# A change to a kernel

A Trainium2 kernel in raw Bass. Each change is traced through the code before it is run; then its result is given, and at the end why.

## The inputs

From the reference program:

~~~python
D_MODEL = 1024
BATCH = 1
SEQ = 256
DEPTH = 2
N_A_LAYERS = DEPTH // 2
N_B_LAYERS = DEPTH - N_A_LAYERS
N_DENSE_LAYERS = (DEPTH + 1) // 2
N_MOE_LAYERS = DEPTH // 2
MLA_HEADS = 8
MLA_NOPE = 64
MLA_ROPE = 32
MLA_V = 64
MLA_QK = MLA_NOPE + MLA_ROPE
MLA_Q_LORA = 384
MLA_KV_LORA = 256
ROPE_BASE = 10000.0
SB_HEADS = 16
SB_KV_HEADS = 4
SB_GROUP = SB_HEADS // SB_KV_HEADS
SB_HEAD_DIM = 64
D_FF = 2816
N_EXPERTS = 8
TOP_K = 2
D_FF_EXPERT = 2816
PLE_DIM = 256
Q_BLOCK = 128
EPS = 1e-6
kernel_name = "yoco_mla_stickbreaking_moe_ple"
~~~

The reference program's inputs, by name, type and shape:

~~~text
x: float32 [1, 256, 1024]
p: float32 [2, 1, 256, 256]
positions: int32 [1, 256]
norm_attn_a: float32 [1, 1024]
w_a_in: float32 [1, 1024, 672]
norm_q_lat: float32 [1, 384]
norm_kv_lat: float32 [1, 256]
w_q_up: float32 [1, 384, 768]
w_kv_up: float32 [1, 256, 1024]
qk_norm_q: float32 [1, 96]
qk_norm_k: float32 [1, 96]
w_a_out: float32 [1, 512, 1024]
norm_kv_shared: float32 [1024]
w_kv_shared: float32 [1024, 512]
norm_attn_b: float32 [1, 1024]
w_q_b: float32 [1, 1024, 1024]
w_o_b: float32 [1, 1024, 1024]
norm_ffn: float32 [2, 1024]
w_ffn_gu: float32 [1, 1024, 5632]
w_ffn_down: float32 [1, 2816, 1024]
w_router: float32 [1, 1024, 8]
w_exp_gu: float32 [1, 8, 1024, 5632]
w_exp_down: float32 [1, 8, 2816, 1024]
norm_ple: float32 [2, 1024]
w_ple_gate: float32 [2, 1024, 1024]
w_ple_up: float32 [2, 256, 1024]
~~~

## The kernel

This version passes the check below. Parts that the changes do not touch are left out, as marked.

~~~python
from contextlib import ExitStack
import math
import numpy as np
import concourse.bass as bass
from concourse import mybir
F32 = mybir.dt.float32
F32R = mybir.dt.float32r
I32 = mybir.dt.int32
ALU = mybir.AluOpType
ACT = mybir.ActivationFunctionType
AX = mybir.AxisListType
P = 128
D = 1024
T = 256
NT = T // P
KD = D // P
EPS = 1e-6
HA, NOPE, ROPE, VD = 8, 64, 32, 64
HALF = ROPE // 2
QK = NOPE + ROPE
# ... lines 21 to 23 left out
HB, G, HD = 16, 4, 64
FF = 2816
GW = 256
NG = FF // GW
# ... lines 28 to 34 stand in the diff
NSLOT = 11
NSPLIT = 3
NEG = -1.0e30
G_ATTN_A, G_FFN, G_PLE, G_KVS, G_ATTN_B, G_LAT = 0, 8, 24, 40, 48, 56
NGAIN = G_LAT + NLAT
def ring_plan():
    order = [("a_in", u) for u in range(3)] + [("q_up", 0), ("q_up", 1), ("kv_up", 0)]
    order += [("a_out", u) for u in range(2)]
    def swiglu(gu, down):
        units = []
        for g in range(NG):
            units += [(gu, 2 * g), (gu, 2 * g + 1)]
# ... lines 47 to 56 left out
def expert_plan():
    def gu(g):
        return [("gu", g, k) for k in range(KD)]
    def down(g):
        return [("down", g, u) for u in range(GROUPS[g][1] // 2)]
    lead = gu(0) + gu(1)
    rest = down(0) + gu(2) + down(1)
    body = rest + gu(0) + down(2) + gu(1)
    alone = rest + down(2)
    place = {("lead", "gu", 0, k): (2048 * (k + 1)) % (8 * 2048) for k in range(KD)}
    place.update({("lead", "gu", 1, k): 1024 * 17 + 2048 * k for k in range(KD)})
    for kind in ("body", "alone"):
# ... lines 69 to 81 left out
def build(nc, a, out):
    order, tail, FRONT = ring_plan()
    LEAD, BODY, ALONE, home, place_free = expert_plan()
# ... lines 85 to 88 left out
    def sb(name, shape, dt=F32, stack=None):
        return (stack or es).enter_context(nc.sbuf_tensor(name, shape, dt))
    def sem(name):
        return es.enter_context(nc.semaphore(name))
    ps = es.enter_context(nc.psum_tensor("ps", [P, 8, 512], F32))
    h = sb("h", [P, NT, D])
    hs = sb("hs", [P, NT, D])
    hnT = sb("hnT", [P, KD, T])
    junk = sb("junk", [P, D])
    ident = sb("ident", [P, P])
    lower = sb("lower", [P, P])
    before = sb("before", [P, P])
# ... lines 101 to 106 stand in the diff
    wr = sb("wr", [P, KD, E])
    ffn_gain = sb("ffn_gain", [P, D])
    sumsq = sb("sumsq", [P, 6, NT])
    rstd = sb("rstd", [P, 6, NT])
    mean_sq = sb("mean_sq", [P, 9 * NT, HA])
    newton = sb("newton", [P, HA])
    before_experts = ExitStack()
    ring = sb("ring", [P, NSLOT, SLOT], F32, before_experts)
    ph = ExitStack()
# ... lines 116 to 130 left out
    latT = sb("latT", [P, NLAT, T], F32, ph)
    kpe = sb("kpe", [P, NT, ROPE], F32, ph)
    kpe_sq = sb("kpe_sq", [P, NT], F32, ph)
    kpe_rot = sb("kpe_rot", [P, NT, ROPE], F32, ph)
    qk = sb("qk", [P, 2, NT, HA, QK], F32, ph)
# ... lines 136 to 142 stand in the diff
    row_max = sb("row_max", [P, 4, 2, 2], F32, ph)
    neg_max = sb("neg_max", [P, 4, 2, 2], F32, ph)
    row_sum = sb("row_sum", [P, 4, 2, 2], F32, ph)
# ... lines 146 to 151 stand in the diff
    ph.close()
    ph = ExitStack()
    w_high = sb("w_high", [P, NSPLIT, SLOT], F32R, ph)
    w_low = sb("w_low", [P, NSPLIT, SLOT], F32R, ph)
    dense_parts = ExitStack()
    dn_high = sb("dn_high", [P, KD, T], F32R, dense_parts)
    dn_low = sb("dn_low", [P, KD, T], F32R, dense_parts)
    d_silu = sb("d_silu", [P, 2, T], F32, dense_parts)
    d_h = sb("d_h", [P, 2, T], F32, dense_parts)
    d_high = sb("d_high", [P, 2, T], F32R, dense_parts)
    d_low = sb("d_low", [P, 2, T], F32R, dense_parts)
    dense_parts.close()
    ph.close()
    ph = ExitStack()
# ... lines 166 to 180 left out
    route = ExitStack()
    lg = sb("lg", [P, NT, E], F32, route)
    cmp_gt = sb("cmp_gt", [P, NT, E, E], F32, route)
    cmp_eq = sb("cmp_eq", [P, NT, E, E], F32, route)
    rank = sb("rank", [P, NT, E], F32, route)
    top = sb("top", [P, NT], F32, route)
    ntop = sb("ntop", [P, NT], F32, route)
    picked = sb("picked", [P, NT, E], F32, route)
# ... lines 189 to 196 stand in the diff
    e_silu = sb("e_silu", [P, 6, P], F32, route)
    e_h = sb("e_h", [P, 6, P], F32, route)
    ehT = sb("ehT", [P, 6, P], F32, route)
    ye_high = sb("ye_high", [P, 2, 512], F32R, route)
    ye_low = sb("ye_low", [P, 2, 512], F32R, route)
    route.close()
# ... lines 203 to 206 left out
    x_in = [sem(f"x_in{t}") for t in range(NT)]
    gains_in, ffn_gain_in, qkg_in, pos_in, p_inS, wr_in = map(sem, ("gains_in", "ffn_gain_in", "qkg_in", "pos_in", "p_arrived", "wr_in"))
    landed = [sem(f"landed{i}") for i in range(EUNITS)]
    pool_chain, dve_chain, act_chain = map(sem, ("pool_chain", "dve_chain", "act_chain"))
    ident_ready, consts_ready, masks_b_ready = map(sem, ("ident_ready", "consts_ready", "masks_b_ready"))
    gains_T, gains_read, p_T, pT_done = map(sem, ("gains_T", "gains_read", "p_T", "pT_done"))
    sq_done, mean_ready, seed_ready, hs_done, hT_done, hnT_done, h_updated = map(
        sem, ("sq_done", "mean_ready", "seed_ready", "hs_done", "hT_done", "hnT_done", "h_updated"))
    angles_done, trig_done = map(sem, ("angles_done", "trig_done"))
    a_ready, lat_sq_done, lat_scaled, lat_T, latT_done = map(
        sem, ("a_ready", "lat_sq_done", "lat_scaled", "lat_T", "latT_done"))
    q_done, kv_done, kpe_copied, tab_done, q_squared, k_squared, squares_read, qk_ready = map(
        sem, ("q_done", "kv_done", "kpe_copied", "tab_done", "q_squared", "k_squared", "squares_read", "qk_ready"))
    qk_T, qT_done, kT_done, kT_high_done = map(sem, ("qk_T", "qT_done", "kT_done", "kT_high_done"))
    sc_ready, sc_read, exp_done, probs_ready, probs_T, probsT_done, oA_ready, oTA_done, a_out_ready, o_b_ready = map(
        sem, ("sc_ready", "sc_read", "exp_done", "probs_ready", "probs_T", "probsT_done", "oA_ready", "oTA_done", "a_out_ready", "o_b_ready"))
    high_done, low_done = map(sem, ("high_done", "low_done"))
    hn_ready, hn_high_done, hn_low_done = map(sem, ("hn_ready", "hn_high_done", "hn_low_done"))
    d_gu_half, d_gu_first, d_gu, d_silu_done, d_act_done, d_high_done, d_low_done, d_down, d_sum_ready = map(
        sem, ("d_gu_half", "d_gu_first", "d_gu", "d_silu_done", "d_act_done", "d_high_done", "d_low_done", "d_down", "d_sum_ready"))
    gate_ready, up_ready, sig_done = map(sem, ("gate_ready", "up_ready", "sig_done"))
# ... lines 228 to 235 stand in the diff
        sem, ("e_T", "e_T_low", "e_T_high", "e_y_low", "e_y_high", "e_scat", "e_added"))
    out_sem = sem("out_stored")
    def slot_of_unit(pos):
# ... lines 239 to 253 left out
    def arrivals(units, slot, first=0):
# ... lines 255 to 265 left out
    def expert_dma(sp_, kind, name, g, i, e):
        f0 = GROUPS[g][0]
        if name == "gu":
            w = a["w_exp_gu"][0, bass.ds(e, 1)].rearrange("e k n -> (e k) n").rearrange("(k p) (s n) -> p k s n", p=P, s=2)
            src = w[:, i, :, f0 * P:(f0 + GROUPS[g][1]) * P]
        else:
            w = a["w_exp_down"][0, bass.ds(e, 1)].rearrange("e k n -> (e k) n")
            src = rows(w, f0 + 2 * i, f0 + 2 * i + 2)
# ... lines 274 to 280 left out
    def unit_dma(sp_, name, u, pos):
# ... lines 282 to 288 left out
        if name == "ffn_gu":
            dst, src = view(pos, 4, 2 * GW), gu_rows(a["w_ffn_gu"][0], u)
# ... lines 291 to 295 left out
        dst, src = view(pos, k1 - k0, n), rows(w, k0, k1)
# ... lines 297 to 303 left out
    def bc(ap, shape):
        return ap.to_broadcast(shape)
    def banks(b0, b1):
        return ps[:, b0:b1, :].rearrange("p b n -> p (b n)")
# ... lines 308 to 317 left out
    def _(sp_):
        for t in range(NT):
            sp_.dma_start(h[:, t, :], a["x"][0, t * P:(t + 1) * P, :]).then_inc(x_in[t], 16)
# ... lines 321 to 323 left out
        )):
            sp_.dma_start(gains_raw[r0:r0 + n, :], a[w].rearrange("l (k d) -> (l k) d", d=P)).then_inc(gains_in, 16)
        sp_.dma_start(gains_raw[G_KVS:G_KVS + 8, :], a["norm_kv_shared"].rearrange("(k d) -> k d", d=P)).then_inc(gains_in, 16)
        sp_.dma_start(pos_i[:, :], a["positions"].rearrange("b (t p) -> p (b t)", p=P), allow_slow_non_contiguous=True).then_inc(pos_in, 16)
        for u in range(6):
            unit_dma(sp_, *order[u], u)
        for w, gain in enumerate((a["qk_norm_q"], a["qk_norm_k"])):
            sp_.dma_start(rope_gain[:, w, :], gain[:, NOPE:].to_broadcast([P, ROPE])).then_inc(qkg_in, 16)
            sp_.dma_start(nope_gain[0:NOPE, w:w + 1], gain[:, 0:NOPE].rearrange("o d -> d o"), allow_slow_non_contiguous=True).then_inc(qkg_in, 16)
        for i in range(2):
            sp_.dma_start(p_in[:, i], a["p"][i, 0].rearrange("(t p) c -> p t c", p=P)).then_inc(p_inS, 16)
        sp_.dma_start(ffn_gain[:, :], a["norm_ffn"][1:2, :].to_broadcast([P, D])).then_inc(ffn_gain_in, 16)
        sp_.dma_start(wr[:, :, :], a["w_router"][0].rearrange("(k p) e -> p k e", p=P)).then_inc(wr_in, 16)
        for pos in range(6, FRONT):
            if pos >= NSLOT:
                sp_.wait_ge(*raw_free(pos - NSLOT))
            unit_dma(sp_, *order[pos], pos)
        def loads(kind, units, n, e_of, free):
            for i, (name, g, u) in enumerate(units):
                c = place_free[free][i]
                if isinstance(n, int):
                    if EUNITS * n + c:
                        sp_.wait_ge(e_used, EUNITS * n + c)
                else:
                    sp_.wait_ge(e_used, n * EUNITS + c)
                expert_dma(sp_, kind, name, g, u, e_of(i))
        for k, (name, g, u) in enumerate(LEAD):
            if k < 7:
                sp_.wait_ge(*released(*order[45 + k]))
# ... lines 353 to 373 stand in the diff
        n = sp_.snap(passes)
        for i, (name, u) in enumerate(tail):
            sp_.wait_ge(e_used, n * EUNITS - (EUNITS - used_count("alone", "down", 0)))
            src = rows(a["w_ple_up"][1], 0, 2) if name == "ple_up1" else rows(a["w_ple_gate"][1], 2 * u, 2 * u + 2)
            sp_.dma_start(tail_view(i), src).then_inc(landed[i], 16)
        for t in range(NT):
            for half in range(2):
                cols = slice(half * 512, (half + 1) * 512)
                sp_.wait_ge(h_updated, 8 + 2 * t + half + 1)
                sp_.dma_start(out[0, t * P:(t + 1) * P, cols], h[:, t, cols]).then_inc(out_sem, 16)
        sp_.wait_ge(out_sem, 16 * 2 * NT)
    @block.gpsimd
    def _(pool):
        chain = [0]
        def link(ins):
            chain[0] += 1
            ins.then_inc(pool_chain, 1)
            pool.wait_ge(pool_chain, chain[0])
# ... lines 392 to 395 left out
        link(pool.affine_select(out=lower[:], in_=ones[:], compare_op=ALU.is_ge, fill=0.0, base=0,
                                pattern=[[-1, P]], channel_multiplier=1))
        link(pool.tensor_scalar(before[:], lower[:], -1.0, 1.0, ALU.mult, ALU.add))
        link(pool.memset(nope_gain[NOPE:, :], 1.0))
        link(pool.memset(maskA[:], 0.0))
        for c in (0, 2):
            link(pool.affine_select(out=maskA[:, c * P:(c + 1) * P], in_=maskA[:, c * P:(c + 1) * P],
                                    compare_op=ALU.is_ge, fill=NEG, base=0, pattern=[[-1, P]], channel_multiplier=1))
        for i in range(HALF):
            f = np.exp(np.float32(np.float32(-math.log(ROPE_BASE)) * np.float32(i) / np.float32(HALF)), dtype=np.float32)
            link(pool.memset(invf[:, i:i + 1], float(f)))
        for base in range(3):
# ... lines 408 to 413 stand in the diff
        pool.wait_ge(h_updated, 4)
        link(pool.memset(negT[:], 0.0))
        pool.affine_select(out=negT[:], in_=negT[:], compare_op=ALU.is_gt, fill=NEG, base=0,
                           pattern=[[1, P]], channel_multiplier=-1).then_inc(masks_b_ready, 1)
    @block.scalar
    def _(act):
        chain = [0]
        def link(ins):
            chain[0] += 1
            ins.then_inc(act_chain, 1)
            act.wait_ge(act_chain, chain[0])
        def load_ln_exp():
            act.preload_act_table_set("natural_log_exp_and_others")
        def rsqrt_seed(r, dst):
            act.wait_ge(mean_ready, r + 1)
            link(act.activation(dst, mean_sq[:, r, 0:dst.shape[1]], ACT.Ln))
            act.activation(dst, dst, ACT.Exp, scale=-0.5).then_inc(seed_ready, 1)
# ... lines 431 to 550 left out
        for t in range(NT):
            act.wait_ge(gate_ready, t + 1)
            act.activation(sig0[:, t, :], banks(4 + 2 * t, 6 + 2 * t), ACT.Sigmoid).then_inc(sig_done, 1)
# ... lines 554 to 558 left out
        act.copy(vB[:].rearrange("p t d -> p (t d)"), ps[:, 1, :]).then_inc(vB_done, 1)
# ... lines 560 to 584 left out
        for t in range(NT):
            act.wait_ge(top_done, t + 1)
            act.activation(gexp[:, t, :], lg[:, t, :], ACT.Exp, bias=ntop[:, t:t + 1]).then_inc(gexp_done, 1)
# ... lines 588 to 647 stand in the diff
        for t in range(NT):
            act.wait_ge(e_added, n * 2 - (1 - t))
            norm_tile(5, t)
# ... lines 651 to 656 left out
    def _(dve):
        chain = [0]
        def link(ins):
            chain[0] += 1
            ins.then_inc(dve_chain, 1)
            dve.wait_ge(dve_chain, chain[0])
# ... lines 663 to 681 left out
        def norm(k, gain, update, dst=hnT, gain2=None, signal=hnT_done, then=None, early=False):
# ... lines 683 to 693 left out
            def turned(t):
                for half in range(2):
                    f = 2 * t + half
                    dve.wait_ge(hT_done, 4 * k + f + 1)
                    src = ps[:, norm_bank(k, t) + half, :].rearrange("p (c n) -> p c n", c=4)
                    if gain is None:
                        ins = dve.tensor_copy(dst[:, 4 * half:4 * half + 4, t * P:(t + 1) * P], src)
                    for d, g in ((dst, gain), (hnT2, gain2)):
                        if g is None:
                            continue
                        gg = bc(gainT[:, g + 4 * half:g + 4 * half + 4].unsqueeze(2), [P, 4, P])
                        ins = dve.tensor_tensor(d[:, 4 * half:4 * half + 4, t * P:(t + 1) * P], src, gg, ALU.mult)
                    ins.then_inc(signal, 1)
# ... lines 707 to 874 left out
        for g in range(G):
            src = ps[HD * (g % 2):HD * (g % 2) + HD, 0, (g // 2) * T:(g // 2 + 1) * T]
# ... lines 877 to 911 left out
        for t in range(NT):
            dve.wait_ge(lg_ready, t + 1)
            link(dve.tensor_copy(lg[:, t, :], ps[:, t, 0:E]))
            dve.tensor_reduce(top[:, t:t + 1], lg[:, t, :], AX.X, ALU.max).then_inc(top_found, 1)
            other = bc(lg[:, t, :].unsqueeze(1), [P, E, E])
            own = bc(lg[:, t, :].unsqueeze(2), [P, E, E])
            dve.tensor_tensor(cmp_gt[:, t], other, own, ALU.is_gt)
            link(dve.tensor_tensor(cmp_eq[:, t], other, own, ALU.is_equal))
            dve.wait_ge(top_found, t + 1)
            dve.tensor_scalar(ntop[:, t:t + 1], top[:, t:t + 1], -1.0, None, ALU.mult).then_inc(top_done, 1)
            link(dve.tensor_tensor(cmp_eq[:, t], cmp_eq[:, t], earlier[:], ALU.mult))
            link(dve.tensor_tensor(cmp_gt[:, t], cmp_gt[:, t], cmp_eq[:, t], ALU.add))
            link(dve.tensor_reduce(rank[:, t, :], cmp_gt[:, t], AX.X, ALU.add))
            dve.tensor_scalar(picked[:, t, :], rank[:, t, :], 2.0, None, ALU.is_lt).then_inc(picked_done, 1)
        dve.wait_ge(gexp_done, NT)
        dve.wait_ge(picked_done, NT)
        link(dve.tensor_tensor(gexp[:], gexp[:], picked[:], ALU.mult))
        link(dve.tensor_reduce(gsum[:], gexp[:], AX.X, ALU.add))
# ... lines 930 to 1015 stand in the diff
            dve.wait_ge(up_ready, NT + t + 1)
            for half in range(2):
                cols = slice(half * 512, (half + 1) * 512)
                dve.wait_ge(sig_done, NT + 2 * t + half + 1)
                link(dve.tensor_tensor(sig1[:, t, cols], sig1[:, t, cols], ps[:, 2 * t + half, :], ALU.mult))
                dve.tensor_tensor(h[:, t, cols], h[:, t, cols], sig1[:, t, cols], ALU.add).then_inc(h_updated, 1)
    @block.tensor
    def _(pe):
# ... lines 1024 to 1027 left out
        pe.transpose(ps[:, 0, 0:NGAIN], gains_raw[:, :], ident[0:NGAIN, 0:NGAIN]).then_inc(gains_T, 1)
# ... lines 1029 to 1123 left out
        def outputs(j):
            pe.wait_ge(probsT_done, j + 1)
            pe.wait_ge(sc_read, 5)
            b, col = 4 + j // 2, (j % 2) * T
# ... lines 1128 to 1140 left out
        def project_tile(name, t, b0, src, nk, ready, k0=0, k1=None):
# ... lines 1142 to 1180 left out
        def d_down_part(i, g):
            pe.wait_ge(low_done, i + 1)
            wh, wl = parts(i, 2, D)
            def product(f, t, last=False):
                tok = slice(t * P, (t + 1) * P)
                for half in range(2):
                    cols = slice(half * 512, (half + 1) * 512)
                    ins = passes3(ps[:, 2 * t + half, :], d_high[:, f, tok], d_low[:, f, tok], wh[:, f, cols], wl[:, f, cols],
                                  g == 0 and f == 0, last)
                return ins
# ... lines 1191 to 1282 left out
        def heads(g):
# ... lines 1284 to 1288 left out
            for part in range(3):
                for par in range(2):
                    own = s[:, (par * 512, par * 512 + 256, 1024 + par * 256)[part]:][:, 0:256]
# ... lines 1292 to 1316 left out
        for t in range(NT):
# ... lines 1318 to 1322 left out
            ins.then_inc(lg_ready, 1)
        pe.wait_ge(consts_ready, 1)
        pe.wait_ge(picked_done, NT)
        pe.matmul(ps[:, 3, 0:E], before[:], picked[:, 0, :], start=True, stop=True)
        pe.matmul(ps[:, 3, E:2 * E], before[:], picked[:, 1, :], start=True, stop=False)
        pe.matmul(ps[:, 3, E:2 * E], ones[:], picked[:, 0, :], start=False, stop=True)
# ... lines 1329 to 1349 stand in the diff
                    pe.wait_ge(e_xg_done, n * 2 + 2)
                if k == 0 and not (g == 0 and isinstance(n, int) and n == 0):
                    pe.wait_ge(e_act_done, n * 3 + g)
                first, last = k == 0, k == KD - 1
                def part(quarter, b, f, nf, bank, c0, start):
# ... lines 1355 to 1392 stand in the diff
                    pe.wait_ge(e_T_low, n * 3 + (g + 1))
                    pe.wait_ge(e_T_high, n * 3 + (g + 1))
                end = g == 2 and u == 2
                for r in range(2):
# ... lines 1397 to 1478 stand in the diff
        for t in range(NT):
            pe.wait_ge(e_added, n * 2 - (1 - t))
            ple_up(1, tail_view(0), t)
# ... lines 1482 to 1510 left out
~~~

## The check

Each version is built for the chip and then run in the instruction-level simulator with its race detector on. The run must end, and the outputs must be finite and agree with the reference within bounds. A version can fail by a data race, a semaphore race, a deadlock, NaN or inf, wrong values, a read of memory that it has not written, or a refusal by the build. The simulator fills memory that was never written with NaN and refuses most reads of bytes that still belong to an earlier tile.

## Change 1, to the kernel above

~~~diff
--- before.py
+++ after.py
@@ -28,7 +28,9 @@
 NF = FF // P
 E = 8
 SLOTS = 96
-NB = SLOTS // 32
+TILES = (3, 3, 3, 2, 3, 3, 3, 2)
+TURN_RANK = (0, 1, 2, 6, 3, 4, 5, 7)
+PINNED = 1024.0
 GROUPS = ((0, 8), (8, 8), (16, 6))
 EUNITS = 35
 SLOT = 2048
@@ -101,6 +103,8 @@
     ones = sb("ones", [P, P])
     slot_no = sb("slot_no", [P, 3, 2 * P])
     earlier = sb("earlier", [P, E, E])
+    turn_rank = sb("turn_rank", [P, E])
+    turn_cap = sb("turn_cap", [P, E])
     gains_raw = sb("gains_raw", [NGAIN, P])
     gainT = sb("gainT", [P, NGAIN])
     pT = sb("pT", [P, 2, 2, T])
@@ -136,7 +140,6 @@
     va = sb("va", [P, NT, HA, VD], F32, ph)
     qk_sq = sb("qk_sq", [P, 2, NT, HA], F32, ph)
     qk_rstd = sb("qk_rstd", [P, 2, NT, HA], F32, ph)
-    k_squares = sb("k_squares", [P, HA * NOPE], F32, ph)
     rot = sb("rot", [P, 4, HA, HALF], F32, ph)
     qkT = sb("qkT", [QK, 2, HA, T], F32, ph)
     probs = sb("probs", [P, 4, 2, 3 * P], F32, ph)
@@ -146,6 +149,7 @@
     row_inv = sb("row_inv", [P, 4, 2, 2], F32, ph)
     numbers = ExitStack()
     slot_no_i = sb("slot_no_i", [P, 3, 2 * P], I32, numbers)
+    k_squares = sb("k_squares", [P, HA * NOPE], F32, numbers)
     numbers.close()
     probsT = sb("probsT", [P, 2, 2, 3 * P], F32, ph)
     oTA = sb("oTA", [P, 4, T], F32, ph)
@@ -189,8 +193,18 @@
     gexp = sb("gexp", [P, NT, E], F32, route)
     gsum = sb("gsum", [P, NT], F32, route)
     gate = sb("gate", [P, NT, E], F32, route)
-    slot_of = sb("slot_of", [P, NT, E + 1], F32, route)
-    counts = sb("counts", [P, E + 1], I32, route)
+    slot_of = sb("slot_of", [P, NT, E], F32, route)
+    load = sb("load", [P, E], F32, route)
+    load_rank = sb("load_rank", [P, E], F32, route)
+    hot = sb("hot", [P, E, E], F32, route)
+    hot_of = sb("hot_of", [P, NT, E, E], F32, route)
+    turn_load = sb("turn_load", [P, E], F32, route)
+    turn_no = sb("turn_no", [P, E], F32, route)
+    turn_gate = sb("turn_gate", [P, NT, E], F32, route)
+    turn_slot = sb("turn_slot", [P, NT, E], F32, route)
+    over_slot = sb("over_slot", [P, NT, E], F32, route)
+    expert_at = sb("expert_at", [P, E], I32, route)
+    excess = sb("excess", [P, E + 1], I32, route)
     pick = sb("pick", [P, NT, 2 * P], F32, route)
     pickT = sb("pickT", [P, 2, T], F32R, route)
     xg = sb("xg", [P, KD, SLOTS], F32, route)
@@ -228,8 +242,8 @@
     k_ready, v_ready, qB_ready, kTB_done, vB_done, qTB_done = map(sem, ("k_ready", "v_ready", "qB_ready", "kTB_done", "vB_done", "qTB_done"))
     z_ready, zm_done, ln_done, sp_done, sum_ready, w_done, att_done, oB_ready, oTB_done = map(
         sem, ("z_ready", "zm_done", "ln_done", "sp_done", "sum_ready", "w_done", "att_done", "oB_ready", "oTB_done"))
-    lg_ready, top_found, top_done, gexp_done, picked_done, pos_ready, route_done = map(
-        sem, ("lg_ready", "top_found", "top_done", "gexp_done", "picked_done", "pos_ready", "route_done"))
+    lg_ready, top_found, top_done, gexp_done, picked_done, pos_ready, route_done, order_done = map(
+        sem, ("lg_ready", "top_found", "top_done", "gexp_done", "picked_done", "pos_ready", "route_done", "order_done"))
     e_pick, e_pickT, e_pickT_done, e_xg, e_xg_done, e_used, e_silu_done, e_act_done = map(
         sem, ("e_pick", "e_pickT", "e_pickT_done", "e_xg", "e_xg_done", "e_used", "e_silu_done", "e_act_done"))
     e_T, e_T_low, e_T_high, e_y_low, e_y_high, e_scat, e_added = map(
@@ -353,21 +367,24 @@
             elif k == 7:
                 sp_.wait_ge(o_b_ready, NT)
             expert_dma(sp_, "lead", name, g, u, 0)
-        loads("body", BODY, 0, lambda i: 1 if BODY[i][0] == "gu" and BODY[i][1] < 2 else 0, "first")
-        for e in range(1, E - 1):
-            nxt = e + 1
-            loads("body", BODY, e, lambda i: nxt if BODY[i][0] == "gu" and BODY[i][1] < 2 else e, "body")
-        loads("alone", ALONE, E - 1, lambda i: E - 1, "end")
-        sp_.wait_ge(route_done, 1)
+        e = 0
+        for n in range(E - 1):
+            if n == 0:
+                sp_.wait_ge(order_done, 1)
+            after = sp_.value_load(expert_at[0:1, n + 1:n + 2], min_val=0, max_val=E - 1)
+            loads("body", BODY, n, lambda i: after if BODY[i][0] == "gu" and BODY[i][1] < 2 else e, "body" if n else "first")
+            e = after
+        loads("alone", ALONE, E - 1, lambda i: e, "end")
         passes = sp_.alloc_register("passes_sp")
         sp_.reg_mov(passes, E)
-        largest = sp_.value_load(counts[0:1, E:E + 1], min_val=0, max_val=T)
-        with sp_.If(largest > SLOTS):
-            with sp_.Fori(0, E) as e:
-                many = sp_.value_load(counts[0:1, bass.ds(e, 1)], min_val=0, max_val=T)
-                with sp_.If(many > SLOTS):
+        largest = sp_.value_load(excess[0:1, E:E + 1], min_val=0, max_val=T)
+        with sp_.If(largest > 0):
+            with sp_.Fori(0, E) as i:
+                more = sp_.value_load(excess[0:1, bass.ds(i, 1)], min_val=0, max_val=T)
+                with sp_.If(more > 0):
                     for base in (1, 2):
                         n = sp_.snap(passes)
+                        e = sp_.value_load(expert_at[0:1, bass.ds(i, 1)], min_val=0, max_val=E - 1)
                         loads("lead", LEAD, n, lambda i: e, "lead")
                         loads("alone", ALONE, n, lambda i: e, "alone")
                         sp_.reg_add(passes, passes, 1)
@@ -408,6 +425,11 @@
             link(pool.iota(slot_no_i[:, base, 0:P].rearrange("p (r s) -> p r s", r=2), pattern=[[0, 2], [1, 64]], base=SLOTS * base, channel_multiplier=0))
             link(pool.iota(slot_no_i[:, base, P:].rearrange("p (r s) -> p r s", r=4), pattern=[[0, 4], [1, 32]], base=SLOTS * base + 64, channel_multiplier=0))
         link(pool.tensor_copy(slot_no[:], slot_no_i[:]))
+        link(pool.memset(turn_cap[:], float(SLOTS)))
+        for i in range(E):
+            link(pool.memset(turn_rank[:, i:i + 1], float(TURN_RANK[i])))
+            if i == 0 or TILES[i] < 3:
+                link(pool.memset(turn_cap[:, i:i + 1], 32.0 * TILES[i] + (0.0 if i else PINNED)))
         link(pool.memset(earlier[:], 1.0))
         pool.affine_select(out=earlier[:], in_=earlier[:], compare_op=ALU.is_ge, fill=0.0, base=-1,
                            pattern=[[1, E], [-1, E]], channel_multiplier=0).then_inc(consts_ready, 1)
@@ -588,60 +610,63 @@
         def used(kind, name, g, n):
             c = used_count(kind, name, g)
             act.wait_ge(e_used, EUNITS * n + c if isinstance(n, int) else n * EUNITS + c)
-        def silu(g, n, kind):
+        def silu(g, n, kind, nb):
             used(kind, "gu", g, n - 1 if kind == "body" and g < 2 else n)
             if g < 2:
-                act.activation(e_silu[:].rearrange("p (b c) n -> p b (c n)", b=NB), ps[:, 0:NB, 0:256], ACT.Silu).then_inc(e_silu_done, 1)
+                act.activation(e_silu[:, 0:2 * nb].rearrange("p (b c) n -> p b (c n)", b=nb), ps[:, 0:nb, 0:256], ACT.Silu).then_inc(e_silu_done, 1)
             else:
-                act.activation(e_silu[:, 0:NB, :], ps[:, 0:NB, 0:P], ACT.Silu)
-                act.activation(e_silu[:, 3, :], ps[:, 0, 256:256 + P], ACT.Silu)
-                act.activation(e_silu[0:64, 4, :], ps[0:64, 1, 256:256 + P], ACT.Silu).then_inc(e_silu_done, 1)
-        def turned_low(g, n):
+                act.activation(e_silu[:, 0:nb, :], ps[:, 0:nb, 0:P], ACT.Silu)
+                ins = act.activation(e_silu[:, nb, :], ps[:, 0, 256:256 + P], ACT.Silu)
+                if nb == 3:
+                    ins = act.activation(e_silu[0:64, 4, :], ps[0:64, 1, 256:256 + P], ACT.Silu)
+                ins.then_inc(e_silu_done, 1)
+        def turned_low(g, n, nb):
             act.wait_ge(e_T, n * 3 + (g + 1))
-            act.copy(ehT[:, 0:3, :].rearrange("p i n -> p (i n)"), ps[:, 5, 0:3 * P]).then_inc(e_T_low, 1)
-        def pick_turned(n):
+            act.copy(ehT[:, 0:nb, :].rearrange("p i n -> p (i n)"), ps[:, 5, 0:nb * P]).then_inc(e_T_low, 1)
+        def pick_turned(n, nb):
             act.wait_ge(e_pickT, n + 1)
-            act.copy(pickT[:].rearrange("p i n -> p (i n)"), ps[:, 7, :]).then_inc(e_pickT_done, 1)
-        def result_high(n, kind):
+            act.copy(pickT[:, 0:nb - 1].rearrange("p i n -> p (i n)"), ps[:, 7, 0:(nb - 1) * T]).then_inc(e_pickT_done, 1)
+        def result_high(n, kind, nb):
             used(kind, "down", 2, n)
-            for part in range(2):
-                act.copy(ye_high[:, part, :], ps[:, 3 + part, :]).then_inc(e_y_high, 1)
-        def first_groups(n):
-            silu(0, n, "lead")
-            turned_low(0, n)
-            pick_turned(n)
-            silu(1, n, "lead")
-        def last_groups(n):
-            turned_low(1, n)
-            silu(2, n, "alone")
-            turned_low(2, n)
-            result_high(n, "alone")
+            for part in range(nb - 1):
+                act.copy(ye_high[:, part, :], ps[:, 3 + part, :]).then_inc(e_y_high, 4 - nb)
+        def first_groups(n, nb):
+            silu(0, n, "lead", nb)
+            turned_low(0, n, nb)
+            pick_turned(n, nb)
+            silu(1, n, "lead", nb)
+        def last_groups(n, nb):
+            turned_low(1, n, nb)
+            silu(2, n, "alone", nb)
+            turned_low(2, n, nb)
+            result_high(n, "alone", nb)
         def both_experts(n):
-            turned_low(1, n)
-            silu(2, n, "body")
-            turned_low(2, n)
-            silu(0, n + 1, "body")
-            result_high(n, "body")
-            turned_low(0, n + 1)
-            pick_turned(n + 1)
-            silu(1, n + 1, "body")
+            nb, nb2 = TILES[n], TILES[n + 1]
+            turned_low(1, n, nb)
+            silu(2, n, "body", nb)
+            turned_low(2, n, nb)
+            silu(0, n + 1, "body", nb2)
+            result_high(n, "body", nb)
+            turned_low(0, n + 1, nb2)
+            pick_turned(n + 1, nb2)
+            silu(1, n + 1, "body", nb2)
         act.preload_act_table(ACT.Silu)
-        first_groups(0)
+        first_groups(0, TILES[0])
         for e in range(E - 1):
             both_experts(e)
-        last_groups(E - 1)
-        act.wait_ge(route_done, 1)
+        last_groups(E - 1, TILES[E - 1])
+        act.wait_ge(order_done, 1)
         passes = act.alloc_register("passes_act")
         act.reg_mov(passes, E)
-        largest = act.value_load(counts[0:1, E:E + 1], min_val=0, max_val=T)
-        with act.If(largest > SLOTS):
-            with act.Fori(0, E) as e:
-                many = act.value_load(counts[0:1, bass.ds(e, 1)], min_val=0, max_val=T)
-                with act.If(many > SLOTS):
+        largest = act.value_load(excess[0:1, E:E + 1], min_val=0, max_val=T)
+        with act.If(largest > 0):
+            with act.Fori(0, E) as i:
+                more = act.value_load(excess[0:1, bass.ds(i, 1)], min_val=0, max_val=T)
+                with act.If(more > 0):
                     for base in (1, 2):
                         n = act.snap(passes)
-                        first_groups(n)
-                        last_groups(n)
+                        first_groups(n, 3)
+                        last_groups(n, 3)
                         act.reg_add(passes, passes, 1)
         n = act.snap(passes)
         load_ln_exp()
@@ -930,86 +955,119 @@
         link(dve.reciprocal(gsum[:], gsum[:]))
         dve.tensor_tensor(gate[:], gexp[:], bc(gsum[:].unsqueeze(2), [P, NT, E]), ALU.mult)
         dve.wait_ge(pos_ready, 1)
-        link(dve.memset(slot_of[:], 0.0))
-        link(dve.scalar_tensor_tensor(out=slot_of[:, :, 0:E], in0=ps[:, 3, 0:NT * E].rearrange("p (t e) -> p t e", t=NT), scalar=1.0,
+        link(dve.scalar_tensor_tensor(out=slot_of[:], in0=ps[:, 3, 0:NT * E].rearrange("p (t e) -> p t e", t=NT), scalar=1.0,
                                       in1=picked[:], op0=ALU.add, op1=ALU.mult))
         link(dve.tensor_scalar(slot_of[:], slot_of[:], -1.0, None, ALU.add))
-        dve.tensor_reduce(counts[:, E:], ps[:, 2, 0:E], AX.X, ALU.max)
-        dve.tensor_copy(counts[:, 0:E], ps[:, 2, 0:E]).then_inc(route_done, 1)
-        def picks(e, base, k):
+        dve.tensor_copy(load[:], ps[:, 2, 0:E]).then_inc(route_done, 1)
+        def order_experts():
+            dve.wait_ge(route_done, 1)
+            link(dve.tensor_scalar(load[:, 0:1], load[:, 0:1], PINNED, None, ALU.add))
+            other, own = bc(load[:].unsqueeze(1), [P, E, E]), bc(load[:].unsqueeze(2), [P, E, E])
+            dve.tensor_tensor(cmp_gt[:, 0], other, own, ALU.is_gt)
+            link(dve.tensor_tensor(cmp_eq[:, 0], other, own, ALU.is_equal))
+            link(dve.tensor_tensor(cmp_eq[:, 0], cmp_eq[:, 0], earlier[:], ALU.mult))
+            link(dve.tensor_tensor(cmp_gt[:, 0], cmp_gt[:, 0], cmp_eq[:, 0], ALU.add))
+            link(dve.tensor_reduce(load_rank[:], cmp_gt[:, 0], AX.X, ALU.add))
+            link(dve.tensor_tensor(hot[:], bc(load_rank[:].unsqueeze(1), [P, E, E]), bc(turn_rank[:].unsqueeze(2), [P, E, E]), ALU.is_equal))
+            dve.tensor_tensor(cmp_gt[:, 0], hot[:], bc(slot_no[:, 0, 0:E].unsqueeze(1), [P, E, E]), ALU.mult)
+            link(dve.tensor_tensor(cmp_gt[:, 1], hot[:], bc(load[:].unsqueeze(1), [P, E, E]), ALU.mult))
+            dve.tensor_reduce(turn_no[:], cmp_gt[:, 0], AX.X, ALU.add)
+            link(dve.tensor_reduce(turn_load[:], cmp_gt[:, 1], AX.X, ALU.add))
+            link(dve.tensor_tensor(turn_load[:], turn_load[:], turn_cap[:], ALU.subtract))
+            link(dve.tensor_scalar(turn_load[:], turn_load[:], 0.0, None, ALU.max))
+            dve.tensor_copy(expert_at[:], turn_no[:])
+            dve.tensor_reduce(excess[:, E:], turn_load[:], AX.X, ALU.max)
+            dve.tensor_copy(excess[:, 0:E], turn_load[:]).then_inc(order_done, 1)
+            for src, dst in ((gate, turn_gate), (slot_of, turn_slot)):
+                link(dve.tensor_tensor(hot_of[:], bc(hot[:].unsqueeze(1), [P, NT, E, E]), bc(src[:].unsqueeze(2), [P, NT, E, E]), ALU.mult))
+                link(dve.tensor_reduce(dst[:], hot_of[:], AX.X, ALU.add))
+            dve.tensor_tensor(over_slot[:], turn_slot[:], bc(turn_cap[:].unsqueeze(1), [P, NT, E]), ALU.subtract)
+            link(dve.tensor_scalar(over_slot[:, :, 1:], over_slot[:, :, 1:], float(SLOTS), None, ALU.add))
+            link(dve.tensor_scalar(over_slot[:, :, 0:1], over_slot[:, :, 0:1], SLOTS + PINNED, None, ALU.add))
+        def picks(slots, base, k, nb):
             if not (isinstance(k, int) and k == 0):
                 dve.wait_ge(e_pickT, k)
+            c = (nb - 1) * P
             for t in range(NT):
-                ins = dve.tensor_scalar(pick[:, t, :], slot_no[:, base, :], slot_of[:, t, bass.ds(e, 1)], None, ALU.is_equal)
+                ins = dve.tensor_scalar(pick[:, t, 0:c], slot_no[:, base, 0:c], slots(t), None, ALU.is_equal)
             ins.then_inc(e_pick, 1)
-        def gathered(k, half):
+        def turn_picks(n):
+            picks(lambda t: turn_slot[:, t, n:n + 1], 0, n, TILES[n])
+        def gathered(k, half, nb):
             dve.wait_ge(e_xg, k * 2 + (half + 1))
-            dve.tensor_copy(xg[:, 4 * half:4 * half + 4, :], ps[:, 7, 0:4 * SLOTS].rearrange("p (k n) -> p k n", k=4)).then_inc(e_xg_done, 1)
-        def product(g, n):
+            dve.tensor_copy(xg[:, 4 * half:4 * half + 4, 0:32 * nb], ps[:, 7, 0:4 * 32 * nb].rearrange("p (k n) -> p k n", k=4)).then_inc(e_xg_done, 1)
+        def product(g, n, nb):
             dve.wait_ge(e_silu_done, n * 3 + (g + 1))
             if g < 2:
-                dve.tensor_tensor(e_h[:].rearrange("p (b c) n -> p b (c n)", b=NB), e_silu[:].rearrange("p (b c) n -> p b (c n)", b=NB),
-                                  ps[:, 0:NB, 256:512], ALU.mult).then_inc(e_act_done, 1)
+                dve.tensor_tensor(e_h[:, 0:2 * nb].rearrange("p (b c) n -> p b (c n)", b=nb), e_silu[:, 0:2 * nb].rearrange("p (b c) n -> p b (c n)", b=nb),
+                                  ps[:, 0:nb, 256:512], ALU.mult).then_inc(e_act_done, 1)
             else:
-                dve.tensor_tensor(e_h[:, 0:NB, :], e_silu[:, 0:NB, :], ps[:, 0:NB, P:2 * P], ALU.mult)
-                dve.tensor_tensor(e_h[:, 3, :], e_silu[:, 3, :], ps[:, 0, 256 + P:512], ALU.mult)
-                dve.tensor_tensor(e_h[0:64, 4, :], e_silu[0:64, 4, :], ps[0:64, 1, 256 + P:512], ALU.mult).then_inc(e_act_done, 1)
-        def turned_high(g, n):
+                dve.tensor_tensor(e_h[:, 0:nb, :], e_silu[:, 0:nb, :], ps[:, 0:nb, P:2 * P], ALU.mult)
+                ins = dve.tensor_tensor(e_h[:, nb, :], e_silu[:, nb, :], ps[:, 0, 256 + P:512], ALU.mult)
+                if nb == 3:
+                    ins = dve.tensor_tensor(e_h[0:64, 4, :], e_silu[0:64, 4, :], ps[0:64, 1, 256 + P:512], ALU.mult)
+                ins.then_inc(e_act_done, 1)
+        def turned_high(g, n, nb):
             dve.wait_ge(e_T, n * 3 + (g + 1))
-            c = 3 * P if g < 2 else P + 64
-            dve.tensor_copy(ehT[:, 3:6, :].rearrange("p i n -> p (i n)")[:, 0:c], ps[:, 6, 0:c]).then_inc(e_T_high, 1)
-        def result_low(n):
-            for part in range(2):
-                dve.wait_ge(e_y_high, n * 2 + (part + 1))
-                dve.tensor_tensor(ye_low[:, part, :], ps[:, 3 + part, :], ye_high[:, part, :].bitcast(F32), ALU.subtract).then_inc(e_y_low, 1)
-        def add_expert(n, e):
+            c = nb * P if g < 2 else (P + 64 if nb == 3 else P)
+            dve.tensor_copy(ehT[:, nb:, :].rearrange("p i n -> p (i n)")[:, 0:c], ps[:, 6, 0:c]).then_inc(e_T_high, 1)
+        def result_low(n, nb):
+            for part in range(nb - 1):
+                dve.wait_ge(e_y_high, n * 2 + (part + 1 if nb == 3 else 2))
+                dve.tensor_tensor(ye_low[:, part, :], ps[:, 3 + part, :], ye_high[:, part, :].bitcast(F32), ALU.subtract).then_inc(e_y_low, 4 - nb)
+        def add_expert(n, i):
             for t in range(NT):
                 dve.wait_ge(e_scat, n * 2 + (t + 1))
-                dve.scalar_tensor_tensor(out=h[:, t, :], in0=banks(3 + 2 * t, 5 + 2 * t), scalar=gate[:, t, bass.ds(e, 1)], in1=h[:, t, :],
+                dve.scalar_tensor_tensor(out=h[:, t, :], in0=banks(3 + 2 * t, 5 + 2 * t), scalar=turn_gate[:, t, bass.ds(i, 1)], in1=h[:, t, :],
                                          op0=ALU.mult, op1=ALU.add).then_inc(e_added, 1)
-        def first_groups(n, e, base, upcoming):
-            picks(e, base, n)
+        def last_groups(n, i, nb):
+            turned_high(1, n, nb)
+            product(2, n, nb)
+            turned_high(2, n, nb)
+            result_low(n, nb)
+            add_expert(n, i)
+        def both_experts(n):
+            nb, nb2 = TILES[n], TILES[n + 1]
+            turned_high(1, n, nb)
+            product(2, n, nb)
             for half in range(2):
-                gathered(n, half)
-            product(0, n)
-            turned_high(0, n)
-            if upcoming is not None:
-                picks(upcoming, 0, n + 1)
-            product(1, n)
-        def last_groups(n, e):
-            turned_high(1, n)
-            product(2, n)
-            turned_high(2, n)
-            result_low(n)
-            add_expert(n, e)
-        def both_experts(n):
-            turned_high(1, n)
-            product(2, n)
-            for half in range(2):
-                gathered(n + 1, half)
-            turned_high(2, n)
-            product(0, n + 1)
-            result_low(n)
+                gathered(n + 1, half, nb2)
+            turned_high(2, n, nb)
+            product(0, n + 1, nb2)
+            result_low(n, nb)
             add_expert(n, n)
-            turned_high(0, n + 1)
-            picks(n + 2, 0, n + 2)
-            product(1, n + 1)
-        dve.wait_ge(route_done, 1)
-        first_groups(0, 0, 0, 1)
-        for e in range(E - 1):
-            both_experts(e)
-        last_groups(E - 1, E - 1)
+            turned_high(0, n + 1, nb2)
+            if n + 2 < E:
+                turn_picks(n + 2)
+            product(1, n + 1, nb2)
+        picks(lambda t: slot_of[:, t, 0:1], 0, 0, TILES[0])
+        for half in range(2):
+            gathered(0, half, TILES[0])
+        order_experts()
+        product(0, 0, TILES[0])
+        turned_high(0, 0, TILES[0])
+        turn_picks(1)
+        product(1, 0, TILES[0])
+        for n in range(E - 1):
+            both_experts(n)
+        last_groups(E - 1, E - 1, TILES[E - 1])
+        dve.wait_ge(order_done, 1)
         passes = dve.alloc_register("passes_dve")
         dve.reg_mov(passes, E)
-        largest = dve.value_load(counts[0:1, E:E + 1], min_val=0, max_val=T)
-        with dve.If(largest > SLOTS):
-            with dve.Fori(0, E) as e:
-                many = dve.value_load(counts[0:1, bass.ds(e, 1)], min_val=0, max_val=T)
-                with dve.If(many > SLOTS):
+        largest = dve.value_load(excess[0:1, E:E + 1], min_val=0, max_val=T)
+        with dve.If(largest > 0):
+            with dve.Fori(0, E) as i:
+                more = dve.value_load(excess[0:1, bass.ds(i, 1)], min_val=0, max_val=T)
+                with dve.If(more > 0):
                     for base in (1, 2):
                         n = dve.snap(passes)
-                        first_groups(n, e, base, None)
-                        last_groups(n, e)
+                        picks(lambda t: over_slot[:, t, bass.ds(i, 1)], base, n, 3)
+                        for half in range(2):
+                            gathered(n, half, 3)
+                        product(0, n, 3)
+                        turned_high(0, n, 3)
+                        product(1, n, 3)
+                        last_groups(n, i, 3)
                         dve.reg_add(passes, passes, 1)
         norm(5, G_PLE + 8, lambda t: None)
         for t in range(NT):
@@ -1329,21 +1387,22 @@
         pe.matmul(ps[:, 2, 0:E], ones[:], picked[:, 0, :], start=True, stop=False)
         pe.matmul(ps[:, 2, 0:E], ones[:], picked[:, 1, :], start=False, stop=True).then_inc(pos_ready, 1)
         pe.wait_ge(route_done, 1)
-        def gather(k, half, spare=0):
-            pe.wait_ge(e_pick, k + (1 + spare))
+        def gather(k, half, nb):
+            pe.wait_ge(e_pick, k + 1)
             if half:
                 pe.wait_ge(e_xg_done, k * 2 + 1)
             elif not (isinstance(k, int) and k == 0):
                 pe.wait_ge(e_pickT_done, k)
+            m = 32 * nb
             for c in range(4 * half, 4 * half + 4):
                 for t in range(NT):
-                    ins = pe.matmul(ps[:, 7, (c % 4) * SLOTS:(c % 4 + 1) * SLOTS], hs[:, t, c * P:(c + 1) * P], pick[:, t, 64:64 + SLOTS],
+                    ins = pe.matmul(ps[:, 7, (c % 4) * m:(c % 4 + 1) * m], hs[:, t, c * P:(c + 1) * P], pick[:, t, 64:64 + m],
                                     start=(t == 0), stop=(t == NT - 1))
             ins.then_inc(e_xg, 1)
         def unit(kind, name, g, i, n):
             expert_landed(pe, unit_no[name, g, i], n)
             return unit_at(kind, name, g, i)
-        def gate_up(kind, g, n, ks=range(KD)):
+        def gate_up(kind, g, n, nb, ks=range(KD)):
             for k in ks:
                 w = unit(kind, "gu", g, k, n)
                 if k == 0 and g == 0:
@@ -1355,38 +1414,38 @@
                     return pe.matmul(ps[32 * quarter:32 * quarter + 32, bank, c0:c0 + 2 * nf * P], xg[:, k, 32 * b:32 * b + 32],
                                      w[:, :, f * P:(f + nf) * P], start=start, stop=last, skip_group_check=True)
                 if g < 2:
-                    for b in range(NB):
+                    for b in range(nb):
                         for j in range(4):
                             ins = part(j, b, 2 * j, 2, b, 0, first)
                 else:
-                    for b in range(NB):
+                    for b in range(nb):
                         for j in range(4):
                             part(j, b, j, 1, b, 0, first)
-                    for b in range(NB):
+                    for b in range(nb):
                         for j in range(2):
                             ins = part((2 * b + j) % 4, b, 4 + j, 1, b // 2, 256, False)
                 ins.then_inc(e_used, 1)
-        def turn(g, n):
+        def turn(g, n, nb):
             pe.wait_ge(e_act_done, n * 3 + (g + 1))
             if not (g == 0 and isinstance(n, int) and n == 0):
                 pe.wait_ge(e_T_low, n * 3 + g)
                 pe.wait_ge(e_T_high, n * 3 + g)
                 if g == 0:
                     pe.wait_ge(e_added, n * 2)
-            for i in range(6 if g < 2 else 4):
-                ins = pe.transpose(ps[:, 5 + i // 3, (i % 3) * P:(i % 3 + 1) * P], e_h[:, i, :], ident[:])
-            if g == 2:
+            for i in range(2 * nb if g < 2 else nb + 1):
+                ins = pe.transpose(ps[:, 5 + i // nb, (i % nb) * P:(i % nb + 1) * P], e_h[:, i, :], ident[:])
+            if g == 2 and nb == 3:
                 ins = pe.transpose(ps[:, 6, P:P + 64], e_h[0:64, 4, :], ident[0:64, 0:64])
             ins.then_inc(e_T, 1)
-        def turned(g, f, b):
+        def turned(g, f, b, nb):
             if g < 2:
                 i, col = 2 * b + f % 2, 32 * (f // 2)
             elif f < 4:
                 i, col = b, 32 * f
             else:
-                i, col = 3 + b // 2, 32 * (2 * (b % 2) + f - 4)
+                i, col = nb + b // 2, 32 * (2 * (b % 2) + f - 4)
             return ehT[:, i, col:col + 32]
-        def down(kind, g, n, us=None):
+        def down(kind, g, n, nb, us=None):
             for u in range(GROUPS[g][1] // 2) if us is None else us:
                 w = unit(kind, "down", g, u, n)
                 if u == 0:
@@ -1397,82 +1456,84 @@
                     for half in range(2):
                         for b in range(2):
                             q = 2 * half + b
-                            pe.matmul(ps[32 * q:32 * q + 32, 3, :], turned(g, 2 * u + r, b), w[:, r, half * 512:(half + 1) * 512],
-                                      start=(g == 0 and u == 0 and r == 0), stop=(end and r == 1))
-                for half in range(2):
+                            ins = pe.matmul(ps[32 * q:32 * q + 32, 3, :], turned(g, 2 * u + r, b, nb), w[:, r, half * 512:(half + 1) * 512],
+                                            start=(g == 0 and u == 0 and r == 0), stop=(end and r == 1))
+                for half in range(2 if nb == 3 else 0):
                     for r in range(2):
                         q = 2 * half + r
-                        ins = pe.matmul(ps[32 * q:32 * q + 32, 4, :], turned(g, 2 * u + r, 2), w[:, r, half * 512:(half + 1) * 512],
+                        ins = pe.matmul(ps[32 * q:32 * q + 32, 4, :], turned(g, 2 * u + r, 2, nb), w[:, r, half * 512:(half + 1) * 512],
                                         start=(g == 0 and u == 0), stop=end)
                 ins.then_inc(e_used, 1)
-        def scatter(n):
+        def scatter(n, nb):
             pe.wait_ge(e_pickT_done, n + 1)
             pe.wait_ge(e_y_low, n * 2 + 2)
             for t in range(NT):
-                for part in range(2):
+                for part in range(nb - 1):
                     for ye in (ye_high, ye_low):
                         for half in range(2):
                             r = slice(64 * half, 64 * half + 64)
                             ins = pe.matmul(ps[:, 3 + 2 * t + half, :], pickT[r, part, t * P:(t + 1) * P], ye[r, part, :],
-                                            start=(part == 0 and ye is ye_high), stop=(part == 1 and ye is ye_low))
+                                            start=(part == 0 and ye is ye_high), stop=(part == nb - 2 and ye is ye_low))
                 ins.then_inc(e_scat, 1)
-        def turn_pick(n):
+        def turn_pick(n, nb):
             pe.wait_ge(e_xg_done, n * 2 + 2)
-            for part in range(2):
+            for part in range(nb - 1):
                 for t in range(NT):
                     ins = pe.transpose(ps[:, 7, part * T + t * P:part * T + (t + 1) * P], pick[:, t, part * P:(part + 1) * P], ident[:])
             ins.then_inc(e_pickT, 1)
-        def first_groups(n, spare=0):
+        def first_groups(n, nb):
             for half in range(2):
-                gather(n, half, spare)
-            gate_up("lead", 0, n)
-            gate_up("lead", 1, n, range(0, 4))
-            turn(0, n)
-            turn_pick(n)
-            gate_up("lead", 1, n, range(4, KD))
-        def last_groups(n):
-            down("alone", 0, n)
-            gate_up("alone", 2, n, range(0, 4))
-            turn(1, n)
-            gate_up("alone", 2, n, range(4, KD))
-            down("alone", 1, n)
-            turn(2, n)
-            down("alone", 2, n)
-            scatter(n)
+                gather(n, half, nb)
+            gate_up("lead", 0, n, nb)
+            turn_pick(n, nb)
+            gate_up("lead", 1, n, nb, range(0, 4))
+            turn(0, n, nb)
+            gate_up("lead", 1, n, nb, range(4, KD))
+        def last_groups(n, nb):
+            down("alone", 0, n, nb)
+            gate_up("alone", 2, n, nb, range(0, 4))
+            turn(1, n, nb)
+            gate_up("alone", 2, n, nb, range(4, KD))
+            down("alone", 1, n, nb)
+            turn(2, n, nb)
+            down("alone", 2, n, nb)
+            scatter(n, nb)
         def both_experts(n):
-            down("body", 0, n)
-            gate_up("body", 2, n, range(0, 4))
-            turn(1, n)
-            gate_up("body", 2, n, range(4, KD))
-            gather(n + 1, 0)
-            down("body", 1, n, range(0, 2))
-            gather(n + 1, 1)
-            down("body", 1, n, range(2, 4))
-            gate_up("body", 0, n + 1, range(0, 4))
-            turn(2, n)
-            gate_up("body", 0, n + 1, range(4, KD))
-            down("body", 2, n)
-            gate_up("body", 1, n + 1, range(0, 2))
-            scatter(n)
-            gate_up("body", 1, n + 1, range(2, 4))
-            turn(0, n + 1)
-            turn_pick(n + 1)
-            gate_up("body", 1, n + 1, range(4, KD))
-        first_groups(0)
+            nb, nb2 = TILES[n], TILES[n + 1]
+            down("body", 0, n, nb)
+            gate_up("body", 2, n, nb, range(0, 4))
+            turn(1, n, nb)
+            gate_up("body", 2, n, nb, range(4, KD))
+            gather(n + 1, 0, nb2)
+            down("body", 1, n, nb, range(0, 2))
+            gather(n + 1, 1, nb2)
+            down("body", 1, n, nb, range(2, 4))
+            gate_up("body", 0, n + 1, nb2, range(0, 4))
+            turn(2, n, nb)
+            gate_up("body", 0, n + 1, nb2, range(4, KD))
+            down("body", 2, n, nb)
+            gate_up("body", 1, n + 1, nb2, range(0, 2))
+            scatter(n, nb)
+            gate_up("body", 1, n + 1, nb2, range(2, 4))
+            turn(0, n + 1, nb2)
+            turn_pick(n + 1, nb2)
+            gate_up("body", 1, n + 1, nb2, range(4, KD))
+        first_groups(0, TILES[0])
         for e in range(E - 1):
             both_experts(e)
-        last_groups(E - 1)
+        last_groups(E - 1, TILES[E - 1])
+        pe.wait_ge(order_done, 1)
         passes = pe.alloc_register("passes_pe")
         pe.reg_mov(passes, E)
-        largest = pe.value_load(counts[0:1, E:E + 1], min_val=0, max_val=T)
-        with pe.If(largest > SLOTS):
-            with pe.Fori(0, E) as e:
-                many = pe.value_load(counts[0:1, bass.ds(e, 1)], min_val=0, max_val=T)
-                with pe.If(many > SLOTS):
+        largest = pe.value_load(excess[0:1, E:E + 1], min_val=0, max_val=T)
+        with pe.If(largest > 0):
+            with pe.Fori(0, E) as i:
+                more = pe.value_load(excess[0:1, bass.ds(i, 1)], min_val=0, max_val=T)
+                with pe.If(more > 0):
                     for base in (1, 2):
                         n = pe.snap(passes)
-                        first_groups(n, spare=1)
-                        last_groups(n)
+                        first_groups(n, 3)
+                        last_groups(n, 3)
                         pe.reg_add(passes, passes, 1)
         n = pe.snap(passes)
         expert_landed(pe, 0, n)
~~~

### Trace

1. The diff in order.
 - Constants: `NB` goes; `TILES`, `TURN_RANK`, `PINNED` come.
 - Persistent SBUF: `turn_rank`, `turn_cap`, 32 bytes each per partition.
 - `k_squares` moves from `ph` into `numbers`, where `probsT` later reuses bytes.
 - Route buffers: `counts` goes; `load`, `load_rank`, `hot`, `hot_of`, `turn_*`, `over_slot`, `expert_at`, `excess` come. Semaphore `order_done` comes.
 - SP: expert numbers are loaded from `expert_at`.
 - Pool: memsets of the new constants.
 - ACT: silu, turns and results are sized by `nb`; `e_y_high` steps by `4 - nb`.
 - DVE: `order_experts`, new picks, and sizing by `nb`.
 - PE: sizing by `nb`, `turn_pick` moved ahead, `spare` removed.

2. Space and reuse. `slot_no_i` takes 3*256*4 = 3072 bytes and `k_squares` 512*4 = 2048. Together they make 5120, inside the 6144 bytes of `probsT` (2*2*384*4), so the move adds no peak. Is `k_squares` finished before `probsT` is written? Its users and the first writer of `probsT` are in lines left out. Route grows by about 1.1 KiB; the total cannot be formed. Nothing is charged to either.

3. Pool constants. `turn_cap` is set to 96, then column 0 to 96 + 1024 = 1120 and columns 3 and 7 to 64. Each memset goes through `link`, and `consts_ready` fires on the later `affine_select`. PE waits `consts_ready` before the matmuls that signal `pos_ready`, and DVE waits `pos_ready`. The constants are therefore written before `order_experts` reads them.

4. Arithmetic of the order. Expert 0 gets +1024, so its rank is 0 and it takes turn 0, which matches the LEAD loads with expert 0. `TURN_RANK` is a permutation and the load ranks are distinct, ties being broken by `earlier`, so `hot[turn, e]` has a single one per row. `slot_no[:, 0, 0:E]` holds 0..7, so `turn_no` is the expert number. Turns 3 and 7 take ranks 6 and 7 with 64 slots. The excess is load minus cap, floored at 0, and turn 0 sheds its 1024 through the 1120 cap. The numbers are right.

5. Waits on SP. `order_done` is awaited before the first BODY load. DVE reaches it after `gathered(0, 0..1)`, which needs only `e_pick` = 1 and PE's two gathers. Those do not need a BODY load, so no cycle appears. The lambdas that name `e` and `after` are called inside `loads` before `e = after`, so late binding does no harm.

6. Pick counts. DVE posts `e_pick` once for turn 0, once through `turn_picks(1)`, and for n+2 = 2..7: eight in all. An overflow pass with n = 8 posts the ninth, and `gather` waits for k + 1 = 9. The removed `spare` matches the removed ninth early pick. For `turn_picks(1)` the wait is `e_pickT` >= 1, which the moved `turn_pick` in `first_groups` supplies after `e_xg_done` >= 2. No deadlock.

7. Sizes for nb = 2. `pick` has 128 columns; columns 64:128 hold slots 0..63, which is what `gather` reads with m = 64. For g = 2, two tiles times two parts fill all four quarters of bank 0 at 256, and `nb + 1` = 3 transposes place them in bank 5 (two) and bank 6 (one). `turned` uses index nb + b//2 = 2, filled by `turned_high`. Scatter has part 0 only; `part == nb - 2` closes it. All written before read.

8. `e_y_high` and `e_y_low`. With nb = 3 there are two steps of 1; with nb = 2 one step of 2, and DVE waits n*2 + 2. After turn n both stand at 2n + 2. The Trainium skill says compute semaphores count by 1, yet does not say a step of 2 is refused on an engine instruction; this is a small residual doubt about the build.

9. Same-engine order in `order_experts`. The Trainium skill's VectorE page warns that the drain between two DVE instructions does not make a read after write safe: without a semaphore, the second can read stale data. So each producer and adjacent consumer is checked.
 - `load` copy: followed by `dve.wait_ge(route_done, 1)`, which closes it.
 - `load[:, 0:1]`, then `cmp_gt`, `cmp_eq`, `load_rank`, `hot`: each consumer follows a linked producer, or a link on a later instruction of this FIFO engine.
 - `turn_no` is unlinked, but three linked instructions on `turn_load` stand before `expert_at` reads it.
 - `turn_load` is linked before `excess` reads it.
 - `hot_of` and `turn_gate`/`turn_slot`: all linked.

10. The tail of the same function:
`dve.tensor_tensor(over_slot[:], turn_slot[:], bc(turn_cap...), ALU.subtract)` carries no `link` and no increment. The next instruction is
`link(dve.tensor_scalar(over_slot[:, :, 1:], over_slot[:, :, 1:], float(SLOTS), None, ALU.add))`. It reads and rewrites columns 1..7 of both token tiles, which the subtraction has just written. Does any wait lie between? `link` issues its instruction first and calls `dve.wait_ge(dve_chain, ...)` afterwards, so that wait guards only what follows. The previous wait, after the `turn_slot` reduce, lies before the subtraction. Nothing orders the write with the read, nor write with write.

11. Could the bytes be disjoint? The producer writes all 16 floats, the consumer touches 14 of them. Could the path be skipped? `order_experts()` is called unconditionally between `gathered(0, ...)` and `product(0, 0, ...)`, so the pair issues on every run, even where no expert overflows and `over_slot` is never consumed. The third instruction, on column 0, follows the linked second one and is ordered.

12. Remaining places. ACT, PE and DVE overflow loops wait `order_done` before `value_load` of `excess`; SP waited earlier. `load` reads bank 2 and posts `route_done` before PE's first gather, so bank 2 is free before `gate_up`. The moved `turn_pick` touches only bank 7, after `e_xg_done` shows it read. No further fault.

13. Weighing. The unordered pair on `over_slot` exists on every run, and the race detector should meet it early in the expert phase. The values otherwise trace correctly, and the step of 2 on a semaphore is only a minor build doubt. The forecast is a data race on DVE between the `over_slot` subtraction and the add that follows.

Verdict before the run: it fails with a data race (chance of passing: 8 in 100).

### Result

The version failed with a data race.

~~~text
RaceCondition: Single-core race (core 0)
READ(over_slot) without proper synchronization with prior op WRITE(over_slot) which is DVE instruction #381, but this READ is only synchronized with DVE instructions through #380.
Prior Instruction I-3951 : DVE TensorTensor wait:S[dve_chain]>=109 out=[dt.float32@over_slot_set:[[16, 128], [1, 16]]] in=[dt.float32@turn_slot_set:[[16, 128], [1, 16]], dt.float32@turn_cap_set:[[8, 128], [0, 2], [1, 8]]] op=AluOpType.subtract 
Current Instruction I-3952 : DVE TensorScalarPtr out=[dt.float32@over_slot_set+1:[[16, 128], [8, 2], [1, 7]]] in=[dt.float32@over_slot_set+1:[[16, 128], [8, 2], [1, 7]], 96] op0=AluOpType.add reverse0=False op1=AluOpType.bypass reverse1=False apply_transpose=False is_tensor_scalar_addr=False is_scalar_tensor_tensor=False is_tensor_tensor_scan=False negate_second_output=False  update:S[dve_chain]++1
~~~

## Trying a fix

Step 10 found this fault. I-3951, DVE instruction #381, subtracts `turn_cap` into all 16 floats of `over_slot` without an increment; I-3952 reads 14 of them while synchronized only through #380. The subtraction needs its own `link`, since the next one waits too late.

~~~diff
--- before.py
+++ after.py
@@ -982,5 +982,5 @@
                 link(dve.tensor_tensor(hot_of[:], bc(hot[:].unsqueeze(1), [P, NT, E, E]), bc(src[:].unsqueeze(2), [P, NT, E, E]), ALU.mult))
                 link(dve.tensor_reduce(dst[:], hot_of[:], AX.X, ALU.add))
-            dve.tensor_tensor(over_slot[:], turn_slot[:], bc(turn_cap[:].unsqueeze(1), [P, NT, E]), ALU.subtract)
+            link(dve.tensor_tensor(over_slot[:], turn_slot[:], bc(turn_cap[:].unsqueeze(1), [P, NT, E]), ALU.subtract))
             link(dve.tensor_scalar(over_slot[:, :, 1:], over_slot[:, :, 1:], float(SLOTS), None, ALU.add))
             link(dve.tensor_scalar(over_slot[:, :, 0:1], over_slot[:, :, 0:1], SLOTS + PINNED, None, ALU.add))
~~~

The added link makes DVE wait for the subtraction before either in-place addition issues, and the chain counter grows with the increment, so later waits stay in step. No bytes or cross-engine waits change. The other printed unlinked writes in `order_experts` have a later linked instruction before their readers. The remaining risk is a fault in the later, shorter expert turns or in left-out lines, which the first stop could have hidden; a pass is likely. Chance of passing: 87 in 100.

The patched version passed the check.

The pass confirms the cause and that no other fault stops the checked run; the patched version was not run on a chip. The link cures the fault: the addition now waits for the subtraction to complete. One sentence of the forecast is false: "The other printed unlinked writes in `order_experts` have a later linked instruction before their readers." The writes to `expert_at` and `excess` reach their readers through `order_done`. No other printed place needs mending.

## Why change 1 failed

The VectorE page of the Trainium skill gives the deciding rule: neither program order nor the drain makes a same-engine read-after-write safe. Before the change `over_slot` did not exist, and the similar in-place steps on `slot_of` were each linked.

A chip is exposed too: the page reports stale reads measured on trn2 between consecutive VectorE instructions without a semaphore. This pair was not run on one. Only overflow passes consume `over_slot`, so wrong results would need an expert over its cap.

The trace in hindsight. Steps 10 and 11 decided it and hold: `link` waits only after issuing, and the pair is issued on every run. Step 2 left open the users of `k_squares` and the first writer of `probsT`, which are in left-out lines. The patched version differs from the failing one only by the added `link`, so its pass settles, for the build and the checked run in the simulator, both that doubt and step 8's doubt about increments of 2 on `e_y_high` and `e_y_low`. It settles neither for a chip.

To carry over. When a change adds VectorE instructions that read what earlier VectorE instructions wrote, check that an explicit drain stands between the two, or a wait that covers the completion of the write or of a later compute instruction on that engine. Where the reader is the very next instruction and no explicit drain stands between the two, only a wait on the writer's own increment, or on an increment that another engine made after such a wait, can serve. A helper that waits after issuing orders only what follows it.
